# Retention output projection: Winograd operand sums rebuilt from unsplit features via a DRAM scratch, and partial products summed in PSUM

A Trainium2 kernel in Tile, reviewed for correctness before it was run.

## The reference

~~~python
import math
import jax
import jax.numpy as jnp
from jax import lax
import numpy as np
D_MODEL = 1024
BATCH = 1
SEQ = 512
DEPTH = 1
DEC_BATCH = 1
DEC_SEQ = 256
PAST_LEN = 128
N_META = 16
NORM_EPS = 1e-6
SSM_WIDTH = D_MODEL // 2
SSM_GROUP = 16
SSM_GROUPS = SSM_WIDTH // SSM_GROUP
SSM_STATE = 64
SSM_DT_MIN = 1e-3
SSM_DT_MAX = 1e-1
RET_HEADS = 4
RET_QK_DIM = 128
RET_V_DIM = 2 * RET_QK_DIM
RET_QK_WIDTH = RET_HEADS * RET_QK_DIM
RET_V_WIDTH = RET_HEADS * RET_V_DIM
RET_CHUNK = 128
ROPE_BASE = 10000.0
D_FF = ((-(-8 * D_MODEL // 3) + 255) // 256) * 256
IN_SPLITS = (SSM_WIDTH, RET_QK_WIDTH, RET_QK_WIDTH, RET_V_WIDTH, RET_V_WIDTH, D_MODEL, D_MODEL)
IN_WIDTH = sum(IN_SPLITS)
IN_SPLIT_POINTS = tuple(sum(IN_SPLITS[:i + 1]) for i in range(len(IN_SPLITS) - 1))
kernel_name = "hybrid_s5_retention_encoder"
def _rmsnorm(x, g):
    xf = x.astype(jnp.float32)
    return xf * lax.rsqrt(jnp.mean(xf * xf, axis=-1, keepdims=True) + NORM_EPS) * g.astype(jnp.float32)
def _rope(x, pos):
    half = x.shape[-1] // 2
    inv = ROPE_BASE ** (-jnp.arange(half, dtype=jnp.float32) / half)
    ang = pos[:, None] * inv[None, :]
    cos = jnp.cos(ang)[None, :, None, :]
    sin = jnp.sin(ang)[None, :, None, :]
    x1, x2 = x[..., :half], x[..., half:]
    return jnp.concatenate([x1 * cos - x2 * sin, x1 * sin + x2 * cos], axis=-1)
def _cplx_scan_combine(e1, e2):
    a1r, a1i, b1r, b1i = e1
    a2r, a2i, b2r, b2i = e2
    return (a1r * a2r - a1i * a2i,
            a1r * a2i + a1i * a2r,
            a2r * b1r - a2i * b1i + b2r,
            a2r * b1i + a2i * b1r + b2i)
def _s5_branch(u, lam_re, lam_im, log_step, b_re, b_im, c_re, c_im, d_skip):
    f32 = jnp.float32
    bsz, seq_len, _ = u.shape
    ug = u.astype(f32).reshape(bsz, seq_len, SSM_GROUPS, SSM_GROUP)
    y = ug * d_skip.astype(f32).reshape(SSM_GROUPS, SSM_GROUP)
    a_shape = (1, seq_len, SSM_GROUPS, SSM_STATE)
    for direction in range(2):
        lr = lam_re[direction].astype(f32)
        li = lam_im[direction].astype(f32)
        dt = jnp.exp(log_step[direction].astype(f32))[:, None]
        mag = jnp.exp(lr * dt)
        ab_re = mag * jnp.cos(li * dt)
        ab_im = mag * jnp.sin(li * dt)
        den = lr * lr + li * li
        nr = ab_re - 1.0
        coef_re = (nr * lr + ab_im * li) / den
        coef_im = (ab_im * lr - nr * li) / den
        br = b_re[direction].astype(f32)
        bi = b_im[direction].astype(f32)
        bb_re = coef_re[..., None] * br - coef_im[..., None] * bi
        bb_im = coef_re[..., None] * bi + coef_im[..., None] * br
        bu_re = jnp.einsum('blgh,gph->blgp', ug, bb_re)
        bu_im = jnp.einsum('blgh,gph->blgp', ug, bb_im)
        a_re = jnp.broadcast_to(ab_re, a_shape)
        a_im = jnp.broadcast_to(ab_im, a_shape)
        _, _, s_re, s_im = lax.associative_scan(
            _cplx_scan_combine, (a_re, a_im, bu_re, bu_im), reverse=(direction == 1), axis=1)
        y = (y + jnp.einsum('blgp,ghp->blgh', s_re, c_re[direction].astype(f32))
             - jnp.einsum('blgp,ghp->blgh', s_im, c_im[direction].astype(f32)))
    return y.reshape(bsz, seq_len, SSM_WIDTH)
def _decay_matrix(log_gf, log_gb, n):
    i = jnp.arange(n)[:, None]
    j = jnp.arange(n)[None, :]
    df = jnp.maximum(i - j, 0).astype(jnp.float32)
    db = jnp.maximum(j - i, 0).astype(jnp.float32)
    return jnp.where(i >= j,
                     jnp.exp(log_gf[:, None, None] * df),
                     jnp.exp(log_gb[:, None, None] * db))
def _retention(q, k, v, log_gf, log_gb):
    bsz, seq_len = q.shape[:2]
    C = RET_CHUNK
    n_chunks = (seq_len - N_META) // C
    qm, km, vm = q[:, :N_META], k[:, :N_META], v[:, :N_META]
    def chunked(t):
        return t[:, N_META:].reshape(bsz, n_chunks, C, RET_HEADS, t.shape[-1])
    qr, kr, vr = chunked(q), chunked(k), chunked(v)
    s_real = jnp.einsum('bnchd,bnshd->bnhcs', qr, kr) * _decay_matrix(log_gf, log_gb, C)
    o_real = jnp.einsum('bnhcs,bnshe->bnche', s_real, vr)
    s_meta = jnp.einsum('bchd,bshd->bhcs', qm, km) * _decay_matrix(log_gf, log_gb, N_META)
    o_meta = jnp.einsum('bhcs,bshe->bche', s_meta, vm)
    pos_c = jnp.arange(C, dtype=jnp.float32)[:, None]
    pos_m = jnp.arange(N_META, dtype=jnp.float32)[:, None]
    xs = (jnp.moveaxis(qr, 1, 0), jnp.moveaxis(kr, 1, 0), jnp.moveaxis(vr, 1, 0))
    wq_f = jnp.exp(log_gf * (pos_c + 1.0))
    wk_f = jnp.exp(log_gf * (C - 1.0 - pos_c))
    carry_f = jnp.exp(log_gf * C)[None, :, None, None]
    state0 = jnp.einsum('bshd,bshe,sh->bhde', km, vm, jnp.exp(log_gf * (N_META - 1.0 - pos_m)))
    def fwd_step(state, chunk):
        qn, kn, vn = chunk
        out = jnp.einsum('bchd,bhde,ch->bche', qn, state, wq_f)
        state = carry_f * state + jnp.einsum('bshd,bshe,sh->bhde', kn, vn, wk_f)
        return state, out
    _, o_fwd = lax.scan(fwd_step, state0, xs)
    wq_b = jnp.exp(log_gb * (C - pos_c))
    wk_b = jnp.exp(log_gb * pos_c)
    carry_b = jnp.exp(log_gb * C)[None, :, None, None]
    def bwd_step(state, chunk):
        qn, kn, vn = chunk
        out = jnp.einsum('bchd,bhde,ch->bche', qn, state, wq_b)
        state = jnp.einsum('bshd,bshe,sh->bhde', kn, vn, wk_b) + carry_b * state
        return state, out
    state_meta, o_bwd = lax.scan(bwd_step, jnp.zeros_like(state0), xs, reverse=True)
    o_meta = o_meta + jnp.einsum('bchd,bhde,ch->bche', qm, state_meta,
                                 jnp.exp(log_gb * (N_META - pos_m)))
    o_real = o_real + jnp.moveaxis(o_fwd + o_bwd, 0, 1)
    return jnp.concatenate(
        [o_meta, o_real.reshape(bsz, n_chunks * C, RET_HEADS, RET_V_DIM)], axis=1)
def _encoder(x, meta_tokens, norm_mix_g, w_in, ssm_lam_re, ssm_lam_im, ssm_log_step,
             ssm_b_re, ssm_b_im, ssm_c_re, ssm_c_im, ssm_d, w_ssm_glu, ret_decay_logit,
             w_ret_out, w_out, norm_ffn_g, w_ffn_in, w_ffn_out, norm_final_g):
    f32 = jnp.float32
    bsz, seq, _ = x.shape
    seq_len = N_META + seq
    h = jnp.concatenate(
        [jnp.broadcast_to(meta_tokens.astype(f32)[None], (bsz, N_META, D_MODEL)), x.astype(f32)], axis=1)
    pos = jnp.arange(seq_len, dtype=f32)
    for layer in range(DEPTH):
        n1 = _rmsnorm(h, norm_mix_g[layer])
        proj = n1 @ w_in[layer].astype(f32)
        u, q, k, v, g_ret, gate_a, gate_b = jnp.split(proj, IN_SPLIT_POINTS, axis=-1)
        y_ssm = jax.nn.gelu(_s5_branch(u, ssm_lam_re[layer], ssm_lam_im[layer], ssm_log_step[layer],
                                       ssm_b_re[layer], ssm_b_im[layer], ssm_c_re[layer],
                                       ssm_c_im[layer], ssm_d[layer]))
        a_val, a_gate = jnp.split(y_ssm @ w_ssm_glu[layer].astype(f32), 2, axis=-1)
        branch_a = a_val * jax.nn.sigmoid(a_gate)
        q = _rope(q.reshape(bsz, seq_len, RET_HEADS, RET_QK_DIM), pos) * (RET_QK_DIM ** -0.5)
        k = _rope(k.reshape(bsz, seq_len, RET_HEADS, RET_QK_DIM), pos)
        v = v.reshape(bsz, seq_len, RET_HEADS, RET_V_DIM)
        log_g = jax.nn.log_sigmoid(ret_decay_logit[layer].astype(f32))
        o = _retention(q, k, v, log_g[0], log_g[1])
        o = o * lax.rsqrt(jnp.mean(o * o, axis=-1, keepdims=True) + NORM_EPS)
        o = o.reshape(bsz, seq_len, RET_V_WIDTH) * jax.nn.silu(g_ret)
        branch_b = o @ w_ret_out[layer].astype(f32)
        mixed = jax.nn.sigmoid(gate_a) * branch_a + jax.nn.sigmoid(gate_b) * branch_b
        h = h + mixed @ w_out[layer].astype(f32)
        n2 = _rmsnorm(h, norm_ffn_g[layer])
        ff_gate, ff_up = jnp.split(n2 @ w_ffn_in[layer].astype(f32), 2, axis=-1)
        h = h + (jax.nn.silu(ff_gate) * ff_up) @ w_ffn_out[layer].astype(f32)
    out = _rmsnorm(h, norm_final_g)
    return out[:, N_META:].astype(x.dtype)
def setup_inputs(seed: int = 0) -> dict:
    key = jax.random.key(seed)
    ks = jax.random.split(key, 24)
    f32 = jnp.float32
    def normal(k, shape):
        return jax.random.normal(k, shape, f32)
    def dense(k, fan_in, fan_out):
        return normal(k, (DEPTH, fan_in, fan_out)) * fan_in ** -0.5
    def gain(k, shape):
        return 1.0 + 0.02 * normal(k, shape)
    ssm_shape = (DEPTH, 2, SSM_GROUPS, SSM_STATE)
    b_shape = (DEPTH, 2, SSM_GROUPS, SSM_STATE, SSM_GROUP)
    c_shape = (DEPTH, 2, SSM_GROUPS, SSM_GROUP, SSM_STATE)
    n_idx = jnp.arange(SSM_STATE, dtype=f32)
    heads = jnp.arange(RET_HEADS, dtype=f32)
    decay_init = jnp.log(2.0 ** (5.0 + heads) - 1.0)
    return {
        "x_prompt": normal(ks[0], (BATCH, SEQ, D_MODEL)),
        "x_sample": normal(ks[1], (DEC_BATCH, DEC_SEQ, D_MODEL)),
        "meta_tokens": 0.5 * normal(ks[2], (N_META, D_MODEL)),
        "norm_mix_g": gain(ks[3], (DEPTH, D_MODEL)),
        "w_in": dense(ks[4], D_MODEL, IN_WIDTH),
        "ssm_lam_re": -0.5 + 0.01 * normal(ks[5], ssm_shape),
        "ssm_lam_im": jnp.pi * n_idx + 0.01 * normal(ks[6], ssm_shape),
        "ssm_log_step": jax.random.uniform(ks[7], (DEPTH, 2, SSM_GROUPS), f32,
                                           math.log(SSM_DT_MIN), math.log(SSM_DT_MAX)),
        "ssm_b_re": normal(ks[8], b_shape) * (2 * SSM_GROUP) ** -0.5,
        "ssm_b_im": normal(ks[9], b_shape) * (2 * SSM_GROUP) ** -0.5,
        "ssm_c_re": 0.5 * normal(ks[10], c_shape),
        "ssm_c_im": 0.5 * normal(ks[11], c_shape),
        "ssm_d": normal(ks[12], (DEPTH, SSM_WIDTH)),
        "w_ssm_glu": dense(ks[13], SSM_WIDTH, 2 * D_MODEL),
        "ret_decay_logit": decay_init + 0.01 * normal(ks[14], (DEPTH, 2, RET_HEADS)),
        "w_ret_out": dense(ks[15], RET_V_WIDTH, D_MODEL),
        "w_out": dense(ks[16], D_MODEL, D_MODEL),
        "norm_ffn_g": gain(ks[17], (DEPTH, D_MODEL)),
        "w_ffn_in": dense(ks[18], D_MODEL, 2 * D_FF),
        "w_ffn_out": dense(ks[19], D_FF, D_MODEL),
        "norm_final_g": gain(ks[20], (D_MODEL,)),
    }
def reference(x_prompt, x_sample, meta_tokens, norm_mix_g, w_in, ssm_lam_re, ssm_lam_im,
              ssm_log_step, ssm_b_re, ssm_b_im, ssm_c_re, ssm_c_im, ssm_d, w_ssm_glu,
              ret_decay_logit, w_ret_out, w_out, norm_ffn_g, w_ffn_in, w_ffn_out, norm_final_g):
    params = (meta_tokens, norm_mix_g, w_in, ssm_lam_re, ssm_lam_im, ssm_log_step,
              ssm_b_re, ssm_b_im, ssm_c_re, ssm_c_im, ssm_d, w_ssm_glu, ret_decay_logit,
              w_ret_out, w_out, norm_ffn_g, w_ffn_in, w_ffn_out, norm_final_g)
    y_prompt = _encoder(x_prompt, *params)
    y_sample = _encoder(x_sample, *params)
    return (y_prompt, y_sample)
_drawn_inputs = setup_inputs
def setup_inputs(seed=0):
    import zlib
    import numpy as np
    out = dict(_drawn_inputs(seed))
    spreads = {}
    factors = {'norm_mix_g': 3.965, 'ssm_lam_re': 8.0, 'norm_ffn_g': 4.087, 'norm_final_g': 2.958}
    for name, (base, spread) in spreads.items():
        noise = np.random.default_rng([zlib.crc32(name.encode()), seed]).standard_normal(out[name].shape)
        drawn = base * np.exp(spread * noise) if base else spread * noise
        out[name] = jnp.asarray(drawn.astype(out[name].dtype))
    for name, factor in factors.items():
        out[name] = (out[name] * factor).astype(out[name].dtype)
    return out
~~~

## The kernel before

This version passed the check below.

Parts that the change does not touch are left out, as marked.

~~~python
import math
from collections import deque
import concourse.bass as bass
import concourse.tile as tile
from concourse import mybir
from concourse.masks import make_identity
F32 = mybir.dt.float32
F32R = mybir.dt.float32r
I32 = mybir.dt.int32
AF = mybir.ActivationFunctionType
ALU = mybir.AluOpType
PSUM = bass.MemoryType.PSUM
DRAM = bass.MemoryType.DRAM
D = 1024
NM = 16
SP = 512
SS = 256
NT = SP + SS
NA = NT + NM
KT = D // 128
H = 4
DV = 256
G = 32
DFF = 2816
KF = DFF // 128
EPS = 1e-6
MAGIC = 12582912.0
QSCALE = 128 ** -0.5
SPILL = 10
WR = 3
WH = 6
EARLY = (1, 2)
AH = 6
WARM = 24
NPLAIN = 20
NC = 3
PV = ((1, 0, 1, 1), (0, 0, 0, 0), (0, 0, 1, 0), (0, 1, 1, 1))
ZR = (0, 1, 0, 1)
PL = {3: (1, 1, 0, 0), 5: (1, 1, 0, 0), 6: (0, 0, 0, 0)}
PLAN = (2, 0, 3, 0, 1, 1)
GE = ((1, 1, 0, 1), (1, 1, 1, 1), (1, 1, 1, 1), (1, 0, 1, 1))
CE = ((1, 0), (1, 1), (1, 0), (1, 1))
RS = ((1, 1, 1, 0), (1, 1, 1, 1), (1, 1, 0, 1), (1, 1, 1, 1))
DE = ((1, 1, 1, 1), (1, 1, 0, 1), (1, 1, 1, 1), (1, 1, 0, 1))
VLP = (0, 1, 2)
SEQ = 'B Z0 A D KS VM F V0 KL QD F C F F V1 F V2 KT S2 F F KU ST QL KR F F O2 S1 VL F Z2 F QU S0 O1 QR F DL Z1 QS F O0 F ZL'
HALF = 3.84
E_T = (0, 0.794)
R_T = (13, 0.997)
D_T = (15, 0.629)
X_T = (45, 1.361)
S_T = (12, 5.4)
T_FREE = 82.607
C_DT = 2.446
Y_T = (73, 3.91)
N0 = 11
def build(nc, tc, I, O):
    V = nc.vector
    A = nc.scalar
    P = nc.gpsimd
    T = nc.tensor
    def pool(name, bufs=1, side=None, space=None):
        kw = {}
        if space is not None:
            kw["space"] = space
        if side is not None:
            kw["side"] = side
        if space is not DRAM:
            kw["reuse_waits"] = "tile"
        return tc.tile_pool(name=name, bufs=bufs, **kw)
    def raw(t):
        return t.bitcast(F32)
    def mm3(out, l, r, start, stop):
# ... lines 74 to 90 left out
    MUL, ADD, SUB = ALU.mult, ALU.add, ALU.subtract
# ... lines 92 to 96 left out
    def leave(cm):
        ctx.remove(cm)
        cm.__exit__(None, None, None)
    dr = enter(pool("dr", space=DRAM))
    uscr = dr.tile([512, 8, 99], F32, name="uscr")
    yscr = dr.tile([512, 8, 97], F32, name="yscr")
    kdscr = dr.tile([G, 16, 15, 16], F32, name="kdscr")
    fbscr = dr.tile([G // 4, 128, 2, 4, 128], F32, name="fbscr")
    kqscr = dr.tile([2 * H, 128, NA], F32, name="kqscr")
    vscr = dr.tile([H, 128, 6, DV], F32, name="vscr")
    vmscr = dr.tile([H, 2 * NM, DV], F32, name="vmscr")
    zscr = dr.tile([H, 128, 6, DV], F32, name="zscr")
    tabscr = dr.tile([H, 128, 6, 256], F32, name="tabscr")
    gascr = dr.tile([KT, 128, NT], F32, name="gascr")
    gbscr = dr.tile([KT, 128, NT], F32, name="gbscr")
# ... lines 112 to 115 left out
    def pair():
        return pp.tile([128, 2, 512], F32, name="pair", tag="pair")
    def single():
        return p1.tile([128, 512], F32, name="single", tag="single")
    cp = enter(pool("cp"))
    ident = cp.tile([128, 128], F32, name="ident")
    make_identity(nc, ident)
    mhalf = cp.tile([128, 8], F32, name="mhalf")
    P.memset(mhalf, -0.5)
    zero8 = cp.tile([128, 8], F32, name="zero8")
# ... lines 126 to 129 left out
    def load(src, p=None):
        if p is None:
            r = wk.tile([128, 1024], F32, name="wraw", tag="wraw", bufs=WR)
        else:
            r = p.tile([128, 1024], F32, name="wrax", tag="wrax")
        nc.sync.dma_start(out=r, in_=src)
        return r
    def convert(x, eng=V, p=wk, bufs=WH, tag="w"):
        hi = p.tile([128, 512], F32R, name="whi", tag=tag + "hi", bufs=bufs)
        lo = p.tile([128, 512], F32R, name="wlo", tag=tag + "lo", bufs=bufs)
        act(hi, x, AF.Copy)
        tt(eng, lo, x, raw(hi), SUB)
        return hi, lo
    def whole(src, **kw):
        box = []
        def first():
            box.append(load(src))
            return convert(box[0][:, 0:512], **kw)
        return [first, lambda: convert(box[0][:, 512:1024], **kw)]
    class Ops:
        def __init__(self, src, ahead):
            self.src, self.q, self.ahead = src, deque(), ahead
        def fill(self, n):
            while len(self.q) < n:
                f = next(self.src, None)
                if f is None:
                    return
# ... lines 157 to 167 left out
    def fetch(*js):
        for j in js:
            if j < len(srcs) and j not in raws:
                raws[j] = load(srcs[j], w4 if j % 4 == 3 else None)
    def plain(j, eng=V):
# ... lines 173 to 176 left out
    def weights():
        for i in range(NPLAIN):
            yield from plain(i, P if i == 3 else V)
        for i in range(12):
            yield from units.pop(i) if i in units else pair_unit(i)
        rq = [ret_unit(44 + 2 * i) for i in range(4)]
        for op in ("p1", "p5", "p2", "p3", "p6", "p7", "p4"):
# ... lines 184 to 188 left out
    def ret_unit(j):
        es = [(V, P)[b] for b in RS[(j - 44) // 2]]
        def pieces():
            g, u = raws[j], raws[j + 1]
            return g[:, 0:512], g[:, 512:1024], u[:, 0:512], u[:, 512:1024]
        def p1():
            fetch(j, j + 1)
            a11, a12, a21, a22 = pieces()
            w = convert(a11)
            tt(es[0], a21, a21, a22, ADD)
            tt(es[1], a11, a21, a11, SUB)
            return w
        def p2():
            a11, a12, a21, a22 = pieces()
            w = convert(a12)
            tt(es[2], a12, a12, a11, SUB)
            return w
        def p6():
            a11, a12, a21, a22 = pieces()
            w = convert(a11)
            tt(es[3], a11, a22, a11, SUB)
            return w
        def p7():
# ... lines 212 to 221 left out
    def pair_unit(i):
# ... lines 223 to 254 left out
        def p4():
            w = convert(pieces()[3])
            if i < 11:
                if i + 1 not in early_sums:
                    units[i + 1] = pair_unit(i + 1)
                early_sums[i + 1]()
# ... lines 261 to 269 left out
    def rstd_of(ss, width, p, n=1, parts=128):
        r = p.tile([128, n], F32, name="rstd", tag="rstd", bufs=4)
        v = p.tile([128, n], F32, name="rvar", tag="rvar", bufs=4)
        y = p.tile([128, n], F32, name="rtmp", tag="rtmp", bufs=4)
# ... lines 274 to 284 left out
    def rstd_from(part, ss, p, n=1):
        r, v, y = (p.tile([128, n], F32, name=m, tag=f"{m}{n}", bufs=3) for m in ("rstd", "rvar", "rtmp"))
        if n == 1:
            ts(P, v, ss, 1.0 / D, MUL, part, ADD)
        else:
            ts(P, v, ss, 1.0 / D, MUL)
            tt(P, v, v, part, ADD)
        tt(P, r, v, mhalf[:, 0:n], ALU.pow)
        if n == 1:
# ... lines 294 to 305 left out
    n1 = [n1p.tile([128, KT, n], F32R, name=f"n1{s}") for s, n in (("hi", NA + NM), ("lo", NA))]
    sp_cm = pool("sp", side="right")
    sp = enter(sp_cm)
    lgc = cp.tile([128, 8], F32, name="lgc")
    dcols = cp.tile([128, 6, 4], F32, name="dcols")
    carry = cp.tile([128, 4], F32, name="carry")
    wm = cp.tile([16, 4], F32, name="wm")
    prm = sp.tile([128, 3, G], F32, name="prm")
    Bb = sp.tile([128, 2, G, 16], F32, name="Bb")
    Cc = sp.tile([128, 2, G, 16], F32, name="Cc")
    pwE = sp.tile([128, 2, 8, G], F32, name="pwE")
    pwF = sp.tile([128, 2, 9, G], F32, name="pwF")
    Dg = sp.tile([48, 16, G], F32, name="Dg")
    dcol = sp.tile([48, G], F32, name="dcol")
    eye = sp.tile([48, 16], F32, name="eye")
    nb = [0]
    tp = []
    def tmp(n=G, dt=F32):
        nb[0] += 1
        return tp[-1].tile([128, n], dt, name=f"pt{nb[0]}", tag="pt", bufs=44 if tp[-1] is x0 else 12)
# ... lines 326 to 359 left out
    pw = sp.tile([128, 2, 9, G], F32, name="pw")
    sc = A8 = None
    def s5_params():
# ... lines 363 to 427 left out
        def powers():
            for st, n in ((1, 1), (2, 2), (4, 4)):
                ts_ = [x0.tile([128, 4, G], F32, name="pq", tag="pq", bufs=4)[:, :n] for _ in range(4)]
                ar = pw[:, 0, st:st + 1, :].to_broadcast([128, n, G])
                ai_ = pw[:, 1, st:st + 1, :].to_broadcast([128, n, G])
                xr, xi = pw[:, 0, 1:1 + n, :], pw[:, 1, 1:1 + n, :]
                for t, a, b in zip(ts_, (xr, xi, xr, xi), (ar, ai_, ai_, ar)):
                    tt(V, t, a, b, MUL)
                    yield
                tt(V, pw[:, 0, st + 1:st + 1 + n, :], ts_[0], ts_[1], SUB)
                yield
                tt(V, pw[:, 1, st + 1:st + 1 + n, :], ts_[2], ts_[3], ADD)
                yield
        bts = [x0.tile([128, G, 16], F32, name="bt", tag="bt", bufs=2) for _ in range(2)]
        def inputs():
            t1, t2, t3, t4, cr, ci, nr = (tmp() for _ in range(7))
            ai = pw[:, 1, 1, :]
            yield from chain(
                lambda: ts(V, nr, pw[:, 0, 1, :], -1.0, ADD),
                lambda: tt(V, t2, ai, li, MUL),
                lambda: tt(V, t3, ai, lr, MUL),
                lambda: tt(V, t1, nr, lr, MUL),
                lambda: tt(V, t4, nr, li, MUL),
                lambda: tt(V, t1, t1, t2, ADD),
                lambda: tt(V, t3, t3, t4, SUB),
                lambda: tt(V, cr, t1, den, MUL),
                lambda: tt(V, ci, t3, den, MUL))
            crb = cr[:, :, None].to_broadcast([128, G, 16])
            cib = ci[:, :, None].to_broadcast([128, G, 16])
# ... lines 457 to 487 left out
    gmix = x0.tile([128, D], F32, name="gmix")
    braw = x0.tile([128, 2, G, 16], F32, name="braw")
    xts = [x0.tile([128, D], F32, name="xt", tag="xt", bufs=7) for _ in range(7)]
    nxs = [x0.tile([128, D], F32, name="nx", tag="nx", bufs=7) for _ in range(7)]
    rows = [128] * 6 + [NM]
    def load_x(i):
        src = I["meta"]
        if i < 6:
            src = I["xp"][128 * i:128 * i + 128] if i < 4 else I["xs"][128 * (i - 4):128 * (i - 4) + 128]
        nc.sync.dma_start(out=xts[i][:rows[i]], in_=src)
    man = tc.manual_schedule()
# ... lines 499 to 518 left out
    def row_scale(i):
        n = rows[i]
        ss = x0.tile([128, 1], F32, name="ss", tag="ss", bufs=4)
# ... lines 522 to 575 left out
    def u_out(m):
        us = s5.tile([128, 8, 99], F32, name="us", tag="us", bufs=2)
# ... lines 578 to 640 left out
    Vt = s5.tile([128, G, 99], F32, name="Vt")
    X = s5.tile([128, 2, G, 99], F32, name="X")
    BK = 4
    NB = G // BK
    def gbank(b, pwt, t0, Bm, neg):
        gs = slice(b * BK, (b + 1) * BK)
        er9 = s5t.tile([128, BK, 9, 16], F32, name="er", tag="er", bufs=2)
        ei9 = s5t.tile([128, BK, 9, 16], F32, name="ei", tag="ei", bufs=2)
# ... lines 649 to 657 left out
        tm = s5.tile([128, BK, 8, 16], F32, name="tm", tag="tm", bufs=1)
        tn = s5t.tile([128, BK, 8, 16], F32, name="tn", tag="tn", bufs=1)
# ... lines 660 to 667 left out
    def e_lane():
        def transposed(e):
            et = s5.tile([128, 2, BK, 128], F32, name="et", tag="et", bufs=2)
# ... lines 671 to 706 left out
    def scan_lane():
        Xf = X.rearrange("p r g c -> p (r g) c")
        A8f = sc[:, 0:128].rearrange("p (k x) -> p k x", k=2)
        def step(dst, src, nseq, parts):
            pv = sc[:parts, 128:128 + 128 * nseq].rearrange("p (s k x) -> p s k x", s=nseq, k=2)
            sh = [parts, nseq, 2, 64]
# ... lines 713 to 730 left out
    def table_lane():
        bms = [s5t.tile([128, 2, BK, 48], F32, name=f"bm{i}") for i in range(2)]
# ... lines 733 to 735 left out
        for b in range(NB + 2):
# ... lines 737 to 754 left out
            if 0 < b < NB + 1:
# ... lines 756 to 758 left out
                ks = s5t.tile([48, BK, 9, 16], F32, name="ks", tag="ks", bufs=2)
# ... lines 760 to 770 left out
    GK = 2 * math.sqrt(2 / math.pi)
    def y_lane():
# ... lines 773 to 775 left out
        def load_t(b2):
            tables(2 * b2 + 1)
            tg = s5.tile([128, 2 * BK, 128], F32, name="tg", tag="tg", bufs=2)
# ... lines 779 to 782 left out
        def load_f(b):
            tables(b)
            fb = s5.tile([128, 2, BK, 128], F32, name="fb", tag="et", bufs=2)
            nc.sync.dma_start(out=fb, in_=fbscr[b])
            return fb
        def carried(b):
            gs = slice(b * BK, (b + 1) * BK)
            sy = s5.tile([128, 2, BK, 97], F32, name="sy", tag="us", bufs=2)
# ... lines 791 to 803 left out
        for b in range(NB + 1):
# ... lines 805 to 819 left out
            if b > 0:
                c = b - 1
                psv = pss.pop(c)
                if c % 2 == 0:
                    yss[c // 2] = s5.tile([128, 2 * BK, 97], F32, name="ys", tag="ys", bufs=2)
                ys = yss[c // 2]
                t1 = s5.tile([128, BK, 97], F32, name="gt1", tag="tm", bufs=1)
# ... lines 827 to 869 left out
    def ret_tables():
        def rt(tag):
            return s5.tile([128, 2, 256], F32, name="rt", tag=tag, bufs=2)
# ... lines 873 to 895 left out
    KH = [slice(0, 4), slice(4, 8)]
    TH = [slice(0, 384), slice(384, 768)]
    def quarter(r, c):
        return [x[:, KH[r], TH[c]] for x in n1]
    B11, B21, T1, T2, B22, T3, T4 = range(7)
    nops = {B11: quarter(0, 0), B21: quarter(1, 0), B22: quarter(1, 1), T1: quarter(0, 1)}
    def rsum(out, op, c, eng):
        hi, lo = (raw(x[:, c]) for x in nops[op])
        tt(eng, out, hi, lo, ADD)
    def n1_split(op, c, x, eng=V):
        hi, lo = nops[op]
        act(hi[:, c], x, AF.Copy)
        tt(eng, lo[:, c], x, raw(hi[:, c]), SUB)
    def sums_lane():
        for c in range(4):
            x, y = (tc_.tile([128, 384], F32, name=n, tag=n) for n in ("sx", "sy"))
            rsum(y, T1, c, P)
            rsum(x, B22, c, P)
            tt(P, x, x, y, SUB)
            rsum(y, B11, c, P)
            yield
            n1_split(T3, c, x)
            tt(P, y, y, x, ADD)
            hi, lo = (raw(t[:, c]) for t in nops[B21])
            tt(P, x, hi, y, SUB)
            tt(P, x, x, lo, ADD)
            yield
            n1_split(T2, c, y)
            n1_split(T4, c, x)
            yield
    dlg = s5.tile([128, 8], F32, name="dlg")
    midx = s5.tile([16, 1], F32, name="midx")
    rel = s5.tile([128, 2, 256], F32, name="rel")
    jrow = s5.tile([128, 256], F32, name="jrow")
# ... lines 930 to 937 left out
    def passed(t):
        clock[0] += t
        while events and events[0][0] <= clock[0] + 0.01:
            run_event(events.popleft()[1])
    cms = {}
    def run_event(name):
        nonlocal tn1, tc_
        if name == "free":
            for n in "es":
                for _ in lanes[n]:
                    pass
# ... lines 949 to 952 left out
            for op in (T4, T3, T2):
                nops[op] = [tn1.tile([128, 4, 384], F32R, name=f"n1t{op}{x}") for x in ("hi", "lo")]
# ... lines 955 to 961 left out
    def bank():
        banked[0] += 1
        return pb.tile([128, 512], F32, name="bank", tag="bank")
    def small(name, bufs=1):
        return gp.tile([128, 384], F32, name=name, tag=name, bufs=bufs)
    def mm3_onto(out, l, r):
        for a, b in ((0, 0), (0, 1), (1, 0)):
            T.matmul(out, l[a], r[b], start=False, stop=False, skip_group_check=True)
    def product(op, ops, kt=4, onto=None):
        w = ws.next()
        ps = bank()[:, :384] if onto is None else onto
        for k in range(kt):
            l, r = [x[:, k * 128:(k + 1) * 128] for x in w], [x[:, k, :] for x in ops[op]]
            if onto is None:
                mm3(ps, l, r, k == 0, k == kt - 1)
            else:
                mm3_onto(ps, l, r)
        return ps
    def gate_pair(i, done):
        def prod(op):
            return product(op, nops)
        q1, u1, u2 = small("q1"), small("u1"), small("u2")
        act(q1, prod(B11), AF.Copy)
        yield
        c11 = small("c", NC)
        tt(V, c11, prod(B21), q1, ADD)
        done(i, 0, 0, c11)
        yield
        tt(V, u1, prod(T2), q1, ADD)
        yield
        c12 = small("c", NC)
        tt(V, c12, prod(B22), u1, ADD)
        yield
        tt(V, u2, prod(T3), u1, ADD)
        yield
        c21 = small("c", NC)
        tt(V, c21, prod(T4), u2, ADD)
        done(i, 1, 0, c21)
        yield
        c22 = small("c", NC)
        p5 = prod(T1)
        tt(V, c12, p5, c12, ADD)
        done(i, 0, 1, c12)
        tt(V, c22, p5, u2, ADD)
        done(i, 1, 1, c22)
        yield
# ... lines 1008 to 1014 left out
    def hilo(name, shape, src, eng=V, p=None):
        p = p or hp
        hi = p.tile(shape, F32R, name=name + "hi", tag=name + "hi")
        lo = p.tile(shape, F32R, name=name + "lo", tag=name + "lo")
        act(hi, src, AF.Copy)
        tt(eng, lo, src, raw(hi), SUB)
        return hi, lo
    def tab(h, name, j, bufs=1, p=None):
        t = (p or hp).tile([128, 2, 256], F32, name=name, tag=name, bufs=bufs)
        nc.sync.dma_start(out=t, in_=tabscr[h][:, 2 * j:2 * j + 2])
        return t
    def rotated(i, n):
        x = (hp if i % 2 else ha).tile([128, NA], F32, name="kr", tag="qr" if i % 2 else "kr", bufs=1 + i % 2)
        s = ha.tile([128, NA], F32, name="sw", tag="sw", bufs=1)
# ... lines 1029 to 1075 left out
    VP = (2, 0, 1)
    def vr():
        return ha.tile([128, 2, DV], F32, name="vr", tag="vr", bufs=2)
# ... lines 1079 to 1091 left out
    def v_split(h, i):
        if i == 0:
            st[h]["v"] = [hp.tile([128, 6, DV], F32R, name=n, tag=n) for n in ("vhi", "vlo")]
        j = 2 * VP[i]
        vhi, vlo = (x[:, j:j + 2] for x in st[h]["v"])
        act(vhi, st[h]["vr", i], AF.Copy)
        tt(P if i in VLP else V, vlo, st[h]["vr", i], raw(vhi), SUB)
        if i == 0:
            v_load(h, 2)
    def k_states(h):
# ... lines 1102 to 1108 left out
        kmw = ha.tile([16, 128], F32, name="kmw", tag="kmw")
# ... lines 1110 to 1112 left out
    def states(h):
        vhi, vlo = st[h]["v"]
        kw = st[h]["kw"]
        S0 = hp.tile([128, DV], F32, name="S0", tag="S0")
        S1 = hp.tile([128, DV], F32, name="S1", tag="S1")
        Sb = hp.tile([128, DV], F32, name="Sb", tag="Sb")
# ... lines 1119 to 1129 left out
    def scores(h, ch):
# ... lines 1131 to 1136 left out
        sr = hp.tile([128, 512], F32, name="sr", tag="sr", bufs=1)
        tt(V, sr, ps, dm.rearrange("p a b -> p (a b)"), MUL)
        st[h]["s", ch] = hilo("sT", [128, 512], sr)
    def outs(h, ch):
# ... lines 1141 to 1154 left out
        ss = hp.tile([128, 2], F32, name="ssr", tag="ssr", bufs=3)
        zo = hp.tile([128, 2, DV], F32, name="zo", tag="zo", bufs=1)
# ... lines 1157 to 1169 left out
    def t1_sum(c, eng):
        x = small(("q1", "u1", "u2")[c]) if c < 3 else hp.tile([128, 512], F32, name="sr", tag="sr", bufs=1)[:, :384]
        b1 = hp.tile([128, 2, DV], F32, name="zo", tag="zo", bufs=1).rearrange("p a b -> p (a b)")[:, :384]
        rsum(x, T1, c, eng)
        rsum(b1, B11, c, eng)
        tt(eng, x, x, b1, SUB)
        t1s[c] = x
    def b_start():
# ... lines 1178 to 1190 left out
        tabs.extend(ha.tile([128, SP + NM], F32, name=n) for n in ("cosT", "sinT"))
# ... lines 1192 to 1218 left out
    def stage():
        return s5.tile([128, NA], F32, name="sgst", tag="sgst", bufs=2)
# ... lines 1221 to 1255 left out
    def v_last(h):
        w = []
        pre = b_steps()
        for g in ((0, 1), (2, 3), (4, 5, 6)):
            ps = [bank() for _ in g]
            for kh in range(2):
                if len(w) < 4:
                    w += ws.two()
                for p, j in zip(ps, g):
                    v_block(p[:128 if j < 6 else 2 * NM, :DV], j, w, kh)
                    next(pre, None)
                if len(g) > 2 and kh == 0:
                    ws.fill(4)
            for p, j in zip(ps, g):
                n = 128 if j < 6 else 2 * NM
                s = small("c", NC)[:n, :DV]
                act(s, p[:n, :DV], AF.Copy)
                nc.sync.dma_start(out=vscr[h][:, j] if j < 6 else vmscr[h], in_=s)
# ... lines 1274 to 1307 left out
    def z_load(h):
        if h < H:
            z = g2.tile([128, 6, DV], F32, name="z", tag="z", bufs=2)
# ... lines 1311 to 1321 left out
    def t1_split(h, c):
        if h == 0:
            n1_split(T1, c, t1s[c])
    for h in range(H):
        calls = {
# ... lines 1327 to 1345 left out
    def operand(p, op):
        return [p.tile([128, 4, 384], F32R, name=f"z{op}{x}") for x in ("hi", "lo")]
    zops = {op: operand(ztp, op) for op in (B11, B21, B22, T1)}
    def z_features(h, r, c, sg):
        yield
        yield
        ps = bank()[:, :384]
        for i in range(3):
            T.transpose(ps[:, i * 128:i * 128 + 128], zs[h][:, 3 * c + i, r * 128:(r + 1) * 128], ident)
        x = sg
        tt(V, x, ps, x, MUL)
        yield
        k = 2 * (h % 2) + r
        if h < 2 and c:
            for t in zops[B11]:
                tt(V, x, x, raw(t[:, k]), SUB)
            yield
        z_split((T1 if c else B11) if h < 2 else (B22 if c else B21), k, x)
        yield
        if h >= 2 and c:
            hi, lo = zops[T1]
            e = P if ZR[k] else V
            tt(e, zr[k], x, raw(hi[:, k]), SUB)
            tt(e, zr[k], zr[k], raw(lo[:, k]), SUB)
    def z_split(op, k, x, eng=V):
        hi, lo = (t[:, k] for t in zops[op])
        act(hi, x, AF.Copy)
        tt(eng, lo, x, raw(hi), SUB)
    todo = []
    def g_done(h, r, c, x):
        s = g2.tile([128, 384], F32, name="gs", tag="gs", bufs=4)
# ... lines 1377 to 1379 left out
    def forward():
        for t in list(todo):
            if next(t, todo) is todo:
                todo.remove(t)
    zr_cm = pool("zr")
    zrp = enter(zr_cm)
    zr = [zrp.tile([128, 384], F32, name=f"zr{i}") for i in range(4)]
    for h in range(H):
        if h:
            z_load(h + 1)
        for _ in gate_pair(h, g_done):
            forward()
    first = {}
    for op in (B11, T1):
        for m in range(2):
            first[m, op] = product(op, zops)
            forward()
    while todo:
# ... lines 1398 to 1405 left out
    glp = enter(gl_cm)
    zops.update({op: operand(zt2, op) for op in (T2, T3, T4)})
    yT = [glp.tile([128, 4, NT], F32R, name=f"yT{x}") for x in ("hi", "lo")]
    def slot(name="sgb"):
        return glp.tile([128, 2, 384], F32, name=name, tag="sgb", bufs=8)
    def small(name):
        return glp.tile([128, 384], F32, name=name, tag=name, bufs=2)
    zy = [t[:, c] for t in (slot("zy"), slot("zy")) for c in range(2)]
    def z_less(dst, src, op, part, sign, es):
        for c in range(4):
            t = raw(zops[op][part][:, c])
            if sign < 0:
                tt(es[c], dst[c], t, src[c], SUB)
            else:
                tt(es[c], dst[c], src[c], t, ADD if sign else SUB)
    def z_splits(op, src):
        for c in range(4):
            z_split(op, c, src[c], P if PL[op][c] else V)
    sgbs = []
    def sgb_load(m):
        t = slot()
        nc.sync.dma_start(out=t, in_=gbscr[m].rearrange("p (b c) -> p b c", b=2))
        sgbs.append(t)
    def gated(m, c, x):
        tt((V, P)[GE[m // 2][2 * (m % 2) + c]], sgbs[m][:, c], x, sgbs[m][:, c], MUL)
    def ret_pair(i, ps=None):
        q1, q5, u, c12 = (small(n) for n in ("q1", "q5", "u", "c12"))
        if ps:
            act(q1, ps[0], AF.Copy)
            act(q5, ps[1], AF.Copy)
            yield
        else:
            act(q1, product(B11, zops), AF.Copy)
            yield
        c = small("c")
        tt(V, c, product(B21, zops), q1, ADD)
        gated(2 * i, 0, c)
        yield
        if not ps:
            act(q5, product(T1, zops), AF.Copy)
            yield
        tt(V, c12, product(B22, zops), q5, ADD)
        yield
        tt(V, u, product(T2, zops), q1, ADD)
        tt((V, P)[CE[i][0]], c12, c12, u, ADD)
        gated(2 * i, 1, c12)
        yield
        tt(V, u, product(T3, zops), u, ADD)
        tt((V, P)[CE[i][1]], q5, q5, u, ADD)
        gated(2 * i + 1, 1, q5)
        yield
        tt(V, u, product(T4, zops), u, ADD)
        gated(2 * i + 1, 0, u)
        yield
    def y_load(m):
        yr = glp.tile([128, 8, 97], F32, name="yr", tag="yr", bufs=2)
        nc.sync.dma_start(out=yr, in_=yscr[128 * m:128 * m + 128])
        return yr
    def y_split(m, yr):
        for lo_, hi_, c0 in ((0, SP, 0), (SP, NT, 65)):
# ... lines 1466 to 1468 left out
            act(oh, yr[:, :, c0:c0 + n], AF.Copy)
            tt(V, ol, yr[:, :, c0:c0 + n], raw(oh), SUB)
    for m in range(4):
        sgb_load(m)
    rp = [ret_pair(m, (first[m, B11], first[m, T1])) for m in range(2)]
    stages = [lambda: z_splits(T2, zr),
              lambda: z_less(zy, zr, B11, 0, 0, [(V, P)[b] for b in PV[0]]),
              lambda: z_less(zy, zy, B11, 1, 0, [(V, P)[b] for b in PV[1]]),
              lambda: z_splits(T3, zy),
              lambda: z_less(zr, zr, B21, 0, -1, [(V, P)[b] for b in PV[2]]),
              lambda: z_less(zr, zr, B21, 1, 1, [(V, P)[b] for b in PV[3]]),
              lambda: z_splits(T4, zr)]
    plan = [lambda n=n: [stages.pop(0)() for _ in range(n)] for n in PLAN]
    for r in rp:
        next(r)
    for i in range(10):
        if i < len(plan):
            plan[i]()
# ... lines 1487 to 1490 left out
    for i in range(2, 4):
        for j, _ in enumerate(ret_pair(i)):
            if j in (2, 4):
                m = 2 * i - 4 + (j > 2)
# ... lines 1495 to 1507 left out
    mx2 = [mxps[0].tile([128, KT, 384], F32R, name=f"mx2{s}") for s in ("hi", "lo")]
    mx1 = [mxps[1].tile([128, KT, 384], F32R, name=f"mx1{s}") for s in ("hi", "lo")]
# ... lines 1510 to 1514 left out
    for m in range(KT):
        sga = glp.tile([128, 2, 384], F32, name="sga", tag="yr", bufs=2)
        nc.sync.dma_start(out=sga, in_=gascr[m].rearrange("p (b c) -> p b c", b=2))
        w = ws.two()
        psg = glu_block(w, 512)
        sg = [small(n) for n in ("q1", "q5")]
        for b in range(2):
            act(sg[b], psg[b], AF.Sigmoid)
            tt(P, sg[b], sg[b], sga[:, b], MUL)
        psv = glu_block(w, 0)
        for b, mxh in enumerate((mx1, mx2)):
            tt(V, sg[b], psv[b], sg[b], MUL)
            tt(P, sg[b], sg[b], sgbs[m][:, b], ADD)
            act(mxh[0][:, m], sg[b], AF.Copy)
            tt(V, mxh[1][:, m], sg[b], raw(mxh[0][:, m]), SUB)
    leave(gl_cm)
    leave(w4_cm)
    hp2 = enter(pool("hp2", side="right"))
    hres = hp2.tile([128, 6, D], F32, name="hres")
    gffn = hp2.tile([128, D], F32, name="gffn")
# ... lines 1535 to 1539 left out
    n2pa = enter(n2pa_cm)
    B11, B21, T1, T2, B22, T3, T4 = range(7)
    n2 = [[n2pa.tile([128, 4, 384], F32R, name=f"n2{op}{s}") for s in ("hi", "lo")] for op in range(2)]
    boxes = {}
    def fetch2(m):
        if m < KF and m not in boxes:
            boxes[m] = load(I["wfi"][2 * m]), load(I["wfi"][2 * m + 1], fp if m % 2 else None)
    def ffn_early(m):
# ... lines 1548 to 1637 left out
    def rows_first(ps, j, mid):
        b1 = wx.tile([128, 4, 128], F32, name="b1", tag="b1", bufs=3)
        for op in (B11, B21):
            hi, lo = at(op, j)
            act(hi, ps[op], AF.Copy)
            tt(V, lo, ps[op], raw(hi), SUB)
        act(b1, ps[0], AF.Copy)
        keep[j] = b1
        mid()
    def rows_second(ps, j, nx, mid):
        b1 = keep[j]
        h21, l21 = (raw(x) for x in at(B21, j))
        hi = {op: at(op, j)[0] for op in (T1, T2, B22, T3, T4)}
        lo = {op: at(op, j)[1] for op in (T1, T2, B22, T3, T4)}
        x1, x2 = (nx[:, c:c + 512].rearrange("p (q c) -> p q c", q=4) for c in (0, 512))
        x3, x4 = (wx.tile([128, 4, 128], F32, name="xc", tag="xc", bufs=2) for _ in range(2))
        def low(e, op, x):
            tt(e, lo[op], x, raw(hi[op]), SUB)
        tt(V, x1, ps[0], b1, SUB)
        act(hi[T1], x1, AF.Copy)
        tt(V, x2, ps[1], x1, SUB)
        act(b1, ps[0], AF.Copy)
        tt(P, x4, h21, x2, SUB)
        act(hi[T2], x2, AF.Copy)
        tt(P, x4, x4, l21, ADD)
        low(V, T1, x1)
        tt(V, x3, ps[1], b1, SUB)
        act(hi[B22], ps[1], AF.Copy)
        mid()
        tt(V, lo[B22], ps[1], raw(hi[B22]), SUB)
        low(V, T2, x2)
        act(hi[T3], x3, AF.Copy)
        act(hi[T4], x4, AF.Copy)
        low(P, T3, x3)
        low(V, T4, x4)
    keep = {}
    def none():
# ... lines 1675 to 1680 left out
    def row_stats(i):
        nx = wx.tile([128, D], F32, name="nx2", tag="nx2", bufs=2)
        ss = wx.tile([128, 1], F32, name="ss", tag="ss", bufs=4)
# ... lines 1684 to 1693 left out
    for i in range(6):
        if i == 3:
# ... lines 1696 to 1698 left out
            n2 += [[n2pb.tile([128, 4, 384], F32R, name=f"n2{op}{s}") for s in ("hi", "lo")]
# ... lines 1700 to 1716 left out
    ws.fill(6)
    pre = {(m, op): product(op, n2) for m in EARLY for op in (B11, B21)}
    ws.fill(4)
    pt = rows_transposed(nxs[5][0])
    rows_second(pt, 2, nxs[5][0], lambda: ws.fill(4))
    for op in (B11, B21):
        pre[0, op] = product(op, n2)
    leave(mx_cms[0])
    leave(we_cm)
# ... lines 1726 to 1729 left out
    def small(name, bufs=1):
        return f1.tile([128, 384], F32, name=name, tag=name, bufs=bufs)
    early = {}
    for m in (0,) + EARLY:
        q1, c11 = small("q1", 3), small("c11", 3)
        act(q1, pre[m, B11], AF.Copy)
        tt(V, c11, pre[m, B21], q1, ADD)
        early[m] = pre[m, B11], c11
    ws.ahead = 4
    ws.fill(4)
# ... lines 1740 to 1749 left out
    ffscr = dr.tile([SPILL, 128, NT], F32, name="ffscr")
    def prod(op, onto=None):
        return product(op, n2, onto=onto)
    def gate(c11):
        sA = small("sA")
        act(sA, c11, AF.Sigmoid)
        tt(V, sA, c11, sA, MUL)
        return sA
    def pair_sum(ps, q1):
        c11 = small("c11", 3)
        tt(V, c11, ps, q1, ADD)
        return c11
    def gated(m, fr):
        q5, u2, c12, sB = (small(n) for n in ("q5", "u2", "c12", "sB"))
        if m in early:
            u, c11 = early[m]
            y = prod(T1)
            act(q5, y, AF.Copy)
            yield
            sA = gate(c11)
        else:
            u = prod(B11)
            q1 = small("q1", 3)
            act(q1, u, AF.Copy)
            yield
            sA = gate(pair_sum(prod(B21), q1))
            y = prod(T1)
            act(q5, y, AF.Copy)
        prod(T2, u)
        act(u2, u, AF.Copy)
        prod(B22, y)
        tt(V, c12, y, u2, ADD)
        act(sB, c12, AF.Sigmoid)
        tt(V, sB, c12, sB, MUL)
        prod(T3, u)
        tt(V, q5, u, q5, ADD)
        tt(V, fr[:, 384:], q5, sB, MUL)
        yield
        prod(T4, u)
        tt(V, fr[:, 0:384], u, sA, MUL)
        if m == 3:
# ... lines 1791 to 1799 left out
    def gated_last(get, fr):
        q1 = small("q1", 3)
        q5, u2, c12, sB = (small(n) for n in ("q5", "u2", "c12", "sB"))
        act(q1, get(B11), AF.Copy)
        sA = gate(pair_sum(get(B21), q1))
        yield
        act(q5, get(T1), AF.Copy)
        tt(V, u2, get(T2), q1, ADD)
        tt(P, c12, u2, q5, ADD)
        yield
        tt(V, c12, get(B22), c12, ADD)
        act(sB, c12, AF.Sigmoid)
        tt(P, sB, c12, sB, MUL)
        yield
        tt(V, u2, get(T3), u2, ADD)
        tt(P, q5, u2, q5, ADD)
        tt(P, fr[:, 384:], q5, sB, MUL)
        yield
        tt(V, u2, get(T4), u2, ADD)
        tt(V, fr[:, 0:384], u2, sA, MUL)
    before = None
    for m in range(KF):
        fr = fp.tile([128, NT], F32, name="fr", tag="fr", bufs=KF - SPILL)
        ffs.append(fr)
        if m == KF - 1:
            break
        g = gated(m, fr)
        next(g)
        if before:
            next(before)
        next(g)
        before = g
    done = [prod(B11)]
    next(before)
    done += [prod(op) for op in range(1, 7)]
# ... lines 1835 to 1838 left out
    for n in ("ahi", "alo"):
        f2r.tile([128, 384], F32R, name=n, tag=n, bufs=AH)
    def fback():
        return f2r.tile([128, NT], F32, name="fback", tag="fback", bufs=SPILL)
    def w21():
        return f2r.tile([128, 1024], F32, name="w21", tag="w21", bufs=6)
# ... lines 1845 to 1850 left out
    def halves_of(a, w, stage):
        ahi = f2r.tile([128, 384], F32R, name="ahi", tag="ahi", bufs=AH)
        whi = wk.tile([128, 512], F32R, name="whi", tag="whi", bufs=WH)
# ... lines 1854 to 1860 left out
        def rest():
            alo = f2r.tile([128, 384], F32R, name="alo", tag="alo", bufs=AH)
            wlo = wk.tile([128, 512], F32R, name="wlo", tag="wlo", bufs=WH)
            tt(V, alo, a, raw(ahi), SUB)
            tt(V, wlo, x, raw(whi), SUB)
            return (ahi, alo), (whi, wlo)
        return rest
    class Pair:
# ... lines 1869 to 1872 left out
        def load(self, hf):
            src = I["wfo"][hf, self.p]
            if hf:
                t = w21()
            elif self.j < WR:
                return load(src)
            else:
                t = f2r.tile([128, 1024], F32, name="w20", tag="w20", bufs=3)
            nc.sync.dma_start(out=t, in_=src)
            return t
        def rows(self):
# ... lines 1884 to 1889 left out
        def operands(self, op):
            if not self.f:
                self.rows()
            (fa, fb), wa = self.f, self.w[0]
            a11, a21, a12, a22 = fa[:, 0:384], fa[:, 384:], fb[:, 0:384], fb[:, 384:]
            b11, b21 = wa[:, 0:512], wa[:, 512:]
            if len(self.w) > 1:
                b12, b22 = self.w[1][:, 0:512], self.w[1][:, 512:]
            stage = op not in (P2, P1) and (op != P4 or self.p in groups[0])
            if op == P2:
                a, b = a12, b21
# ... lines 1901 to 1923 left out
    def f2src():
        it = f2items()
        begun = [next(it)()]
        def one():
            f = next(it, None)
            begun.append(f and f())
            return begun.pop(0)()
        for _ in range(7 * len(order)):
            yield one
# ... lines 1933 to 1952 left out
    def slot8(i):
        return pc.tile([128, 512], F32, name=f"acc{i % 8}", tag=f"acc{i % 8}")
# ... lines 1955 to 1960 left out
    fss = f2.tile([128, 12], F32, name="fss")
# ... lines 1962 to 1964 left out
    def row_tile():
        return f2.tile([128, 512], F32, name="yq", tag="yq", bufs=7)
# ... lines 1967 to 1976 left out
    def square(h, s):
        yo = f2.tile([128, 512], F32, name="yo", tag="yo", bufs=1)
# ... lines 1979 to 2133 left out
def kernel(**inputs):
# ... lines 2135 to 2138 left out
    ins = {k: nc.dram_tensor(f"in_{k}", a.shape, F32, kind="ExternalInput").ap() for k, a in arrays.items()}
    outs = {
        "yp": nc.dram_tensor("out_yp", (SP, D), F32, kind="ExternalOutput").ap(),
        "ys": nc.dram_tensor("out_ys", (SS, D), F32, kind="ExternalOutput").ap(),
# ... lines 2143 to 2148 left out
~~~

## The change

The change cuts the vector work around the retention output projection. The unsplit B11 and B21 features are kept: B11 stays in SBUF for the T1 difference, and both go to a DRAM scratch from which T3 and T4 each need one subtraction. T1 is built directly in `zr`, so T2 also becomes one subtraction. In `ret_pair` the B22, T2, T3 and T4 products now accumulate onto the PSUM banks of T1 and B11, as the feed-forward part already does.

~~~diff
--- before.py
+++ after.py
@@ -33,14 +33,13 @@
 AH = 6
 WARM = 24
 NPLAIN = 20
 NC = 3
-PV = ((1, 0, 1, 1), (0, 0, 0, 0), (0, 0, 1, 0), (0, 1, 1, 1))
+PV = ((1, 0, 1, 0), (0, 1, 0, 1))
 ZR = (0, 1, 0, 1)
 PL = {3: (1, 1, 0, 0), 5: (1, 1, 0, 0), 6: (0, 0, 0, 0)}
-PLAN = (2, 0, 3, 0, 1, 1)
+PLAN = (2, 1, 1, 1)
 GE = ((1, 1, 0, 1), (1, 1, 1, 1), (1, 1, 1, 1), (1, 0, 1, 1))
-CE = ((1, 0), (1, 1), (1, 0), (1, 1))
 RS = ((1, 1, 1, 0), (1, 1, 1, 1), (1, 1, 0, 1), (1, 1, 1, 1))
 DE = ((1, 1, 1, 1), (1, 1, 0, 1), (1, 1, 1, 1), (1, 1, 0, 1))
 VLP = (0, 1, 2)
 SEQ = 'B Z0 A D KS VM F V0 KL QD F C F F V1 F V2 KT S2 F F KU ST QL KR F F O2 S1 VL F Z2 F QU S0 O1 QR F DL Z1 QS F O0 F ZL'
@@ -1351,23 +1350,24 @@
         yield
         ps = bank()[:, :384]
         for i in range(3):
             T.transpose(ps[:, i * 128:i * 128 + 128], zs[h][:, 3 * c + i, r * 128:(r + 1) * 128], ident)
-        x = sg
-        tt(V, x, ps, x, MUL)
-        yield
         k = 2 * (h % 2) + r
-        if h < 2 and c:
-            for t in zops[B11]:
-                tt(V, x, x, raw(t[:, k]), SUB)
-            yield
-        z_split((T1 if c else B11) if h < 2 else (B22 if c else B21), k, x)
-        yield
-        if h >= 2 and c:
-            hi, lo = zops[T1]
-            e = P if ZR[k] else V
-            tt(e, zr[k], x, raw(hi[:, k]), SUB)
-            tt(e, zr[k], zr[k], raw(lo[:, k]), SUB)
+        op = (T1 if c else B11) if h < 2 else (B22 if c else B21)
+        x = zr[k] if op == T1 else sg
+        tt(V, x, ps, sg, MUL)
+        yield
+        if op == T1:
+            tt(V, x, x, zx.pop(k), SUB)
+            yield
+        z_split(op, k, x)
+        if not c:
+            nc.sync.dma_start(out=zxscr[op][k], in_=x)
+            if op == B11:
+                zx[k] = x
+        yield
+        if op == B22:
+            tt(P if ZR[k] else V, zr[k], x, zr[k], SUB)
     def z_split(op, k, x, eng=V):
         hi, lo = (t[:, k] for t in zops[op])
         act(hi, x, AF.Copy)
         tt(eng, lo, x, raw(hi), SUB)
@@ -1383,8 +1383,10 @@
                 todo.remove(t)
     zr_cm = pool("zr")
     zrp = enter(zr_cm)
     zr = [zrp.tile([128, 384], F32, name=f"zr{i}") for i in range(4)]
+    zx = {}
+    zxscr = {op: dr.tile([4, 128, 384], F32, name=f"zxscr{op}") for op in (B11, B21)}
     for h in range(H):
         if h:
             z_load(h + 1)
         for _ in gate_pair(h, g_done):
@@ -1409,16 +1411,17 @@
     def slot(name="sgb"):
         return glp.tile([128, 2, 384], F32, name=name, tag="sgb", bufs=8)
     def small(name):
         return glp.tile([128, 384], F32, name=name, tag=name, bufs=2)
-    zy = [t[:, c] for t in (slot("zy"), slot("zy")) for c in range(2)]
-    def z_less(dst, src, op, part, sign, es):
+    def z_load_back(op):
+        ts_ = [slot("zb") for _ in range(2)]
+        for i, t in enumerate(ts_):
+            nc.sync.dma_start(out=t, in_=zxscr[op][2 * i:2 * i + 2].rearrange("k p c -> p k c"))
+        return [t[:, c] for t in ts_ for c in range(2)]
+    t3, t4 = z_load_back(B11), z_load_back(B21)
+    def z_less(dst, a, b, es):
         for c in range(4):
-            t = raw(zops[op][part][:, c])
-            if sign < 0:
-                tt(es[c], dst[c], t, src[c], SUB)
-            else:
-                tt(es[c], dst[c], src[c], t, ADD if sign else SUB)
+            tt((V, P)[es[c]], dst[c], a[c], b[c], SUB)
     def z_splits(op, src):
         for c in range(4):
             z_split(op, c, src[c], P if PL[op][c] else V)
     sgbs = []
@@ -1428,35 +1431,39 @@
         sgbs.append(t)
     def gated(m, c, x):
         tt((V, P)[GE[m // 2][2 * (m % 2) + c]], sgbs[m][:, c], x, sgbs[m][:, c], MUL)
     def ret_pair(i, ps=None):
-        q1, q5, u, c12 = (small(n) for n in ("q1", "q5", "u", "c12"))
+        q1, q5, u2, c12 = (small(n) for n in ("q1", "q5", "u", "c12"))
         if ps:
-            act(q1, ps[0], AF.Copy)
-            act(q5, ps[1], AF.Copy)
+            u, y = ps
+            act(q1, u, AF.Copy)
+            act(q5, y, AF.Copy)
             yield
         else:
-            act(q1, product(B11, zops), AF.Copy)
+            u = product(B11, zops)
+            act(q1, u, AF.Copy)
             yield
         c = small("c")
         tt(V, c, product(B21, zops), q1, ADD)
         gated(2 * i, 0, c)
         yield
         if not ps:
-            act(q5, product(T1, zops), AF.Copy)
-            yield
-        tt(V, c12, product(B22, zops), q5, ADD)
-        yield
-        tt(V, u, product(T2, zops), q1, ADD)
-        tt((V, P)[CE[i][0]], c12, c12, u, ADD)
+            y = product(T1, zops)
+            act(q5, y, AF.Copy)
+            yield
+        product(B22, zops, onto=y)
+        yield
+        product(T2, zops, onto=u)
+        act(u2, u, AF.Copy)
+        tt(V, c12, y, u2, ADD)
         gated(2 * i, 1, c12)
         yield
-        tt(V, u, product(T3, zops), u, ADD)
-        tt((V, P)[CE[i][1]], q5, q5, u, ADD)
+        product(T3, zops, onto=u)
+        tt(V, q5, u, q5, ADD)
         gated(2 * i + 1, 1, q5)
         yield
-        tt(V, u, product(T4, zops), u, ADD)
-        gated(2 * i + 1, 0, u)
+        product(T4, zops, onto=u)
+        tt(V, sgbs[2 * i + 1][:, 0], u, sgbs[2 * i + 1][:, 0], MUL)
         yield
     def y_load(m):
         yr = glp.tile([128, 8, 97], F32, name="yr", tag="yr", bufs=2)
         nc.sync.dma_start(out=yr, in_=yscr[128 * m:128 * m + 128])
@@ -1471,14 +1478,12 @@
     for m in range(4):
         sgb_load(m)
     rp = [ret_pair(m, (first[m, B11], first[m, T1])) for m in range(2)]
     stages = [lambda: z_splits(T2, zr),
-              lambda: z_less(zy, zr, B11, 0, 0, [(V, P)[b] for b in PV[0]]),
-              lambda: z_less(zy, zy, B11, 1, 0, [(V, P)[b] for b in PV[1]]),
-              lambda: z_splits(T3, zy),
-              lambda: z_less(zr, zr, B21, 0, -1, [(V, P)[b] for b in PV[2]]),
-              lambda: z_less(zr, zr, B21, 1, 1, [(V, P)[b] for b in PV[3]]),
-              lambda: z_splits(T4, zr)]
+              lambda: z_less(t3, zr, t3, PV[0]),
+              lambda: z_splits(T3, t3),
+              lambda: z_less(t4, t4, zr, PV[1]),
+              lambda: z_splits(T4, t4)]
     plan = [lambda n=n: [stages.pop(0)() for _ in range(n)] for n in PLAN]
     for r in rp:
         next(r)
     for i in range(10):
~~~

## The check

The check is the build for the chip, then a run in the instruction-level simulator with its race detector on. The run must end, and the outputs must be finite and agree with the reference within bounds. The ways it can end:

A. it passes
B. a data race: two accesses to the same memory (SBUF, PSUM or DRAM) that nothing orders, a PSUM bank conflict among them
C. a semaphore race: a wait that different increments can meet, or an increment or clear that is not ordered with a wait and can change what the wait sees
D. deadlock or hang: instructions wait on each other for ever, whether the build finds the cycle, the simulator stops, or the run times out
E. NaN or inf turns up in an output or on the way
F. wrong values: finite, but they differ from the reference by more than the check allows
G. a read of memory that was never written or still holds another tile's data, or an access out of bounds
H. the build refuses the kernel: no space, an operand or instruction that the hardware rules do not allow, or a check of the builder such as low-precision accumulation
I. the chip stops the program with an error

## The review, before the run

**Slots of the `gs` tag (least trusted).** `g_done` allocates `s = g2.tile([128, 384], F32, name="gs", tag="gs", bufs=4)`. Before the change, a B11 tile was last read by its own `z_split`. Now `zx[k] = x` keeps it until `tt(V, x, x, zx.pop(k), SUB)` in the T1 generator of the same `k`.

`gate_pair` yields seven times. `done` runs before yield 2 for (r,c)=(0,0), before yield 6 for (1,0), and before yield 7 for (0,1) and (1,1). Each `forward()` advances every generator one step. Step 3 is the transpose and multiply; step 4 is the split, or for T1 the subtraction.

- s0 (head 0, B11, k=0) is written before yield 2.
- s1 (B11, k=1) is written before yield 6, so its split falls at head 1 yield 2.
- s2 and s3 (T1) are written before yield 7. They reach step 3 at head 1 yield 2 and the subtractions at head 1 yield 3.
- s4 (head 1, B11, k=2) is written before head 1 yield 2.

When s4 is first written, s0 and s1 still await the yield-3 subtractions, and s2 and s3 still await the yield-2 multiplies. That is five live tiles in four slots. In the old code s0 was finished at head 0 yield 5, so four slots were exactly enough.

If instructions keep program order, this closes a cycle:

- The activation that should write s4 (its line is elided) waits for s0's release, hence for the V subtraction.
- V first reaches the `lo` subtraction in `z_split` for s1 at head 1 yield 2.
- That subtraction needs `act(hi, x, AF.Copy)`, which ScalarE has queued behind the s4 activation.

No engine can move. `man = tc.manual_schedule()` is opened earlier, and the hand-built lookahead (`ws.fill`, `forward`, `PLAN`) suggests that program order still holds here. Its end is not visible. If the scheduler may reorder, s4 is merely delayed and the kernel proceeds.

**`sgb` slots.** t3 and t4 take four of eight and `sgb_load(0..3)` takes the rest. Later loads must wait for the T3 and T4 splits at loop trips 1 and 3. The placement of those loads is elided, so this is a smaller doubt of the same kind.

**Algebra, checked.** T1 = B12−B11 in `zr`. `tt(..., zr[k], x, zr[k], SUB)` gives T2 = B22−T1. T3 = T2−B11 and T4 = B21−T2, the same as before with fewer roundings. In `ret_pair`, y becomes P5+P3 and u becomes P1+P6, then +P7, then +P4. `q5` is copied from y before B22 lands on it. All four outputs agree with the old formulas.

**PSUM, checked.** Each bank opens with a start matmul, and the later `mm3_onto` uses `start=False`. By the Trainium skill's page "PSUM — Partial Sum Buffer", such a write adds where the written bits are set, and they are. Reads between accumulations are tracked. The first two pairs hold four banks plus one temporary, while the feed-forward part already holds six.

**Engine rules, checked.** The last product is multiplied on V from PSUM. No GpSimd instruction takes u or y. Each V instruction has at most one PSUM input.

**Step counts, checked.** A pair with `ps` still has six yields, and one without has seven. The weight order B11, B21, T1, B22, T2, T3, T4 is unchanged. `PLAN` sums to five for five stages, and T2, T3 and T4 are split by trips 0, 1 and 3, before their products.

**Scratch, checked.** `zxscr[op]` is written for all four `k` before the traced load back. The shapes [2,128,384] to [128,2,384] match. The framework tracks the dependency.

**Initialisation, checked.** `zr[k]` is written by T1 at heads 0 and 1 before B22 reads it at heads 2 and 3.

Chances: A 0.24, B 0.02, C 0.01, D 0.62, E 0.01, F 0.03, G 0.04, H 0.02, I 0.01.

Forecast: D

## The result

The version deadlocked.

~~~text
DeadlockException: Deadlock detected!
Tile gs_5828 (needed by I-5829, InstActivation from kernel.py::88) is waiting for a slot of tag 'gs' (without tag= or offset=, a tile's tag is its name) of pool 'g2' (bufs=4); all of that tag's slots are held by gs_5659, gs_5748, gs_5771, gs_5775.
Tile wrax_5848 (needed by I-5849, InstDMACopy from kernel.py::134) is waiting for a slot of tag 'wrax' (without tag= or offset=, a tile's tag is its name) of pool 'w4' (bufs=1); all of that tag's slots are held by wrax_5406.
If the tiles on a line above must be live at the same time, raise bufs= for their tag or give some of them another tag.
  line 2149, in kernel: with tile.TileContext(nc) as tc:
~~~

## The repair

A later version passed the same check. Against the failing version:

~~~diff
--- before.py
+++ after.py
@@ -1351,25 +1351,24 @@
         ps = bank()[:, :384]
         for i in range(3):
             T.transpose(ps[:, i * 128:i * 128 + 128], zs[h][:, 3 * c + i, r * 128:(r + 1) * 128], ident)
         k = 2 * (h % 2) + r
         op = (T1 if c else B11) if h < 2 else (B22 if c else B21)
         x = zr[k] if op == T1 else sg
         tt(V, x, ps, sg, MUL)
         yield
         if op == T1:
-            tt(V, x, x, zx.pop(k), SUB)
+            for t in zops[B11]:
+                tt(V, x, x, raw(t[:, k]), SUB)
             yield
         z_split(op, k, x)
         if not c:
             nc.sync.dma_start(out=zxscr[op][k], in_=x)
-            if op == B11:
-                zx[k] = x
         yield
         if op == B22:
             tt(P if ZR[k] else V, zr[k], x, zr[k], SUB)
     def z_split(op, k, x, eng=V):
         hi, lo = (t[:, k] for t in zops[op])
         act(hi, x, AF.Copy)
         tt(eng, lo, x, raw(hi), SUB)
     todo = []
     def g_done(h, r, c, x):
@@ -1378,19 +1377,18 @@
         tt((V, P)[DE[h][2 * r + c]], s, x, s, MUL)
         todo.append(z_features(h, r, c, s))
     def forward():
         for t in list(todo):
             if next(t, todo) is todo:
                 todo.remove(t)
     zr_cm = pool("zr")
     zrp = enter(zr_cm)
     zr = [zrp.tile([128, 384], F32, name=f"zr{i}") for i in range(4)]
-    zx = {}
     zxscr = {op: dr.tile([4, 128, 384], F32, name=f"zxscr{op}") for op in (B11, B21)}
     for h in range(H):
         if h:
             z_load(h + 1)
         for _ in gate_pair(h, g_done):
             forward()
     first = {}
     for op in (B11, T1):
         for m in range(2):
~~~

## Which parts matter

Each of these was run through the same check:

- only the part of the repair at lines 1360 to 1360 (from `tt(V, x, x, zx.pop(k), SUB)`) of the failing version: passed the check

## Why

**The fault.** The T1 step now reads the B11 feature tile itself: `tt(V, x, x, zx.pop(k), SUB)`, after `zx[k] = x` kept it. That tile is the `gs` tile from `g_done`, declared with `tag="gs", bufs=4`. The late read stretches its life past the point where a fifth `gs` tile must be written.

**Order of events.** Call the `gs` tiles s0, s1, … in code order. `gate_pair` yields seven times per head, and after each yield `forward()` moves every waiting generator on one step. `done` makes s0 before yield 2, s1 before yield 6, and s2 and s3 before yield 7 of head 0. It makes s4 before yield 2 of head 1. At the first write of s4, the four older tiles stand as follows:

- s0 was multiplied at head 0 yield 4 and split and stored at yield 5. Its only remaining reader is the subtraction for `k` = 0, at head 1 yield 3.
- s1 was multiplied at head 1 yield 1. Its split and store come at yield 2, and its subtraction at yield 3.
- s2 and s3 are T1 tiles. Each is last read by `tt(V, x, ps, sg, MUL)`, at head 1 yield 2.

So every slot is held by a read that stands later in the code than the write of s4. This is the first place in the loop where that holds.

The tool's line fits this picture. One activation needs a new `gs` tile and four `gs` tiles hold all the slots. The spacing of the numbers (89, 23, 4, then 53) matches four products, one product, none, then the next head's first two.

**Closing the cycle.** Any of the four slots would do, and the soonest free are those of s2 and s3. In `forward()`, s1 comes before s2. VectorE therefore meets s1's `tt(eng, lo, x, raw(hi), SUB)` before s2's multiply. That subtraction needs `act(hi, x, AF.Copy)`, which stands on ScalarE after the activation that writes s4. With both engines kept in code order, nothing moves.

**The `wrax` line.** `wrax_5848` has a higher number than the stuck activation, and its holder `wrax_5406` a lower one. The one-line run left pool `w4` alone and passed, so this wait is not a separate fault. The likely reading is that the holder's remaining conversions stood behind the stuck activation.

**The repair.** Only one line matters: the subtraction goes back to `for t in zops[B11]:` with `tt(V, x, x, raw(t[:, k]), SUB)`. It reads the resident hi and lo halves. The `gs` tile then ends at its split and its store to `zxscr`. For s0 that is head 0 yield 5, before s4 in code order, so s4 takes its slot.

The run of that line alone passed with `zx[k] = x` and `zx = {}` still present. A Python reference does not hold a slot; a later device read does. Deleting those lines is tidying.

This is a cure, since the lifetime itself is shortened. The price is one more VectorE subtraction per T1 piece. Raising `gs` to five slots would also fit the count above, but that is not run, and the room in `g2` is not shown.

**Not settled.** `tc.manual_schedule()` is opened, but the lines that follow it are left out. Strict engine order in this loop is inferred from the deadlock. The activation line inside `g_done` is also left out; the tool gives its number, its kind and line 88, which lies among the left-out lines near the top.

## On a chip

The build stops, so no program reaches a chip. If the same instruction order and the same slot waits were run, ScalarE and VectorE would wait on each other for ever, which fits the Trainium skill's page "Debugging Trainium Hangs", where an unsatisfiable set of waits is one cause of a hang. The rest is inferred from the code and the tool message; no chip run is shown.

## The review in hindsight

The forecast D was right, and so was the place. The deciding step was counting generator steps against `gate_pair` yields until it reached "That is five live tiles in four slots", together with the comparison that in the old code s0 was finished by head 0 yield 5.

One link is loose. The review says the s4 activation "waits for s0's release, hence for the V subtraction". Any of the four slots would serve, and s2 and s3 fall free a step earlier, at their multiply. On this reading the cycle still closes because `for t in list(todo)` steps s1 before s2. That puts s1's `lo` subtraction ahead of s2's multiply on VectorE. The review does say that V "first reaches" s1's `lo` subtraction, which is right, but it does not name the loop order that puts this ahead of s2's multiply.

The second doubt, about `sgb` slots, came to nothing: the one-line run left those lines as they were and passed.

## What to carry to other kernels

When a change reads an old tile again instead of a derived copy, recount the live tiles of its tag at every later first write, because the added read moves the slot's release. Here one extra reader turned a four-slot tag that exactly fitted into one that was a slot short. In generator-driven code, write down which step each generator has reached when a new tile is first written, and check that, when all slots of the tag are taken, at least one of the tiles then holding them has its last reader before that write, or has a last reader that waits neither for that write nor for anything queued behind it. Removing the late device read was enough; the Python dictionary that kept the tile did no harm.
